# A change to a kernel

A Trainium2 kernel in raw Bass. Each change is traced through the code before it is run; then its result is given, and at the end why.

## The inputs

From the reference program:

~~~python
D_MODEL = 2048
BATCH = 1
SEQ = 256
DEPTH = 1
DEC_BATCH = 8
DEC_SEQ = 4
PAST_LEN = 256
PAGE_SIZE = 128
D_MIX = D_MODEL
CONV_CH = D_MIX // 2
CONV_W = 31
N_HEADS = 8
HEAD_DIM = (D_MIX - CONV_CH) // N_HEADS
ATT_W = N_HEADS * HEAD_DIM
ROT_DIM = HEAD_DIM // 4
ROPE_THETA = 500000.0
WINDOWS = (128, 512, 2048)
DILATIONS = (1, 4, 16)
Q_BLOCK = 128
WIN_MAX = max(WINDOWS)
ATT_SCALE = HEAD_DIM ** -0.5
IN_COLS = 2 * CONV_CH + 3 * ATT_W
N_ADA = 6
PEER_HEADS = 8
PEER_NKEYS = 128
PEER_DK = 128
PEER_TOPK = 16
N_EXPERTS = PEER_NKEYS * PEER_NKEYS
TOK_BLOCK = 128
EPS = 1e-6
kernel_name = 'hymba_conformer_dilated_peer_decode_step'
_drawn_inputs = setup_inputs
def setup_inputs(seed: int = 0) -> dict:
    key = jax.random.key(seed)
    ks = jax.random.split(key, 24)
    def nrm(k, shape, scale):
        return jax.random.normal(k, shape, jnp.float32) * scale
    lw = min(WIN_MAX, PAST_LEN)
    return {
        'x_prompt': nrm(ks[0], (BATCH, SEQ, D_MODEL), 1.0),
        'x_sample': nrm(ks[1], (DEC_BATCH, DEC_SEQ, D_MODEL), 1.0),
        'cache_k': nrm(ks[2], (DEPTH, DEC_BATCH, lw, N_HEADS, HEAD_DIM), 1.0),
        'cache_v': nrm(ks[3], (DEPTH, DEC_BATCH, lw, N_HEADS, HEAD_DIM), 1.0),
        'state_conv': nrm(ks[4], (DEPTH, DEC_BATCH, CONV_W - 1, CONV_CH), 0.5),
        'c_prompt': nrm(ks[5], (BATCH, D_MODEL), 1.0),
        'c_sample': nrm(ks[6], (DEC_BATCH, D_MODEL), 1.0),
        'w_ada': nrm(ks[7], (DEPTH, D_MODEL, N_ADA * D_MODEL), 0.1 * D_MODEL ** -0.5),
        'b_ada': nrm(ks[8], (DEPTH, N_ADA * D_MODEL), 0.01),
        'norm1_g': 1.0 + nrm(ks[9], (DEPTH, D_MODEL), 0.02),
        'w_in': nrm(ks[10], (DEPTH, D_MODEL, IN_COLS), D_MODEL ** -0.5),
        'conv_w': nrm(ks[11], (DEPTH, CONV_W, CONV_CH), CONV_W ** -0.5),
        'conv_b': nrm(ks[12], (DEPTH, CONV_CH), 0.01),
        'conv_ln_g': 1.0 + nrm(ks[13], (DEPTH, CONV_CH), 0.02),
        'conv_ln_b': nrm(ks[14], (DEPTH, CONV_CH), 0.01),
        'attn_out_g': 1.0 + nrm(ks[15], (DEPTH, N_HEADS, HEAD_DIM), 0.02),
        'w_out': nrm(ks[16], (DEPTH, D_MIX, D_MODEL), D_MIX ** -0.5),
        'norm2_g': 1.0 + nrm(ks[17], (DEPTH, D_MODEL), 0.02),
        'peer_wq': nrm(ks[18], (DEPTH, D_MODEL, PEER_HEADS * 2 * PEER_DK), D_MODEL ** -0.5),
        'peer_keys': nrm(ks[19], (DEPTH, PEER_HEADS, 2, PEER_NKEYS, PEER_DK), PEER_DK ** -0.5),
        'peer_u': nrm(ks[20], (DEPTH, N_EXPERTS, D_MODEL), D_MODEL ** -0.5),
        'peer_v': nrm(ks[21], (DEPTH, N_EXPERTS, D_MODEL), PEER_HEADS ** -0.5),
        'final_g': 1.0 + nrm(ks[22], (D_MODEL,), 0.02),
    }
def setup_inputs(seed=0):
    import zlib
    import numpy as np
    out = dict(_drawn_inputs(seed))
    spreads = {}
    factors = {'conv_b': 3.907,
     'conv_ln_g': 25.892,
     'conv_ln_b': 52.957,
     'final_g': 22.194,
     'attn_out_g': 18.397,
     'norm2_g': 14.639}
    for name, (base, spread) in spreads.items():
        noise = np.random.default_rng([zlib.crc32(name.encode()), seed]).standard_normal(out[name].shape)
        drawn = base * np.exp(spread * noise) if base else spread * noise
        out[name] = jnp.asarray(drawn.astype(out[name].dtype))
    for name, factor in factors.items():
        out[name] = (out[name] * factor).astype(out[name].dtype)
    return out
~~~

## The kernel

This version passes the check below. Parts that the changes do not touch are left out, as marked.

~~~python
from contextlib import ExitStack
import concourse.bass as bass
from concourse import mybir
F32 = mybir.dt.float32
F32R = mybir.dt.float32r
BF16 = mybir.dt.bfloat16
U32 = mybir.dt.uint32
ALU = mybir.AluOpType
ACT = mybir.ActivationFunctionType
AX_X = mybir.AxisListType.X
P = 128
D = 2048
KC = D // P
SEQ = 256
DB, DS = 8, 4
TS = DB * DS
T = SEQ + TS
# ... lines 18 to 24 left out
GW_P = HIST + SEQ
GW_S = HIST + DS
# ... lines 27 to 36 left out
ND = 208
NGT = T - ND
TBLKS = ND // TB
# ... lines 40 to 50 left out
ADA_TILES = N_ADA * D // 512
# ... lines 52 to 61 left out
Q_PEER = Q_WQ + KC // 2
CW = 32
# ... lines 64 to 84 stand in the diff
SILU_JOBS = 4
ADA_BESIDE = (0, 1, 0, 1, 0, 1, 0, 1, 0, 0)
# ... lines 87 to 98 left out
M_CP, M_NP, M_CS, M_NS, M_RC, M_RS, M_PERM = 0, 384, 768, 1056, 1344, 1632, 1920
M_N = M_PERM + P
# ... lines 101 to 106 stand in the diff
        return nc.alloc_sbuf_tensor_at(name, shape, dt, offset=offset)
    def sb(name, shape, dt=F32):
# ... lines 109 to 119 left out
    act_hl = sb("act_hl", [P, KC, 2, T], F32R)
    act_hi, act_lo = act_hl[:, :, 0, :], act_hl[:, :, 1, :]
    x_at = base[0]
# ... lines 123 to 127 left out
    rs_at = base[0]
# ... lines 129 to 133 left out
    tmp_s = sb("tmp_s", [P, 2, TS])
    small = sb("small", [P, 64])
    peer = base[0]
# ... lines 137 to 166 left out
    hF = at("hF", [P, KC, T], F32, zone + 27136)
# ... lines 168 to 192 left out
    gl_ahead = at("gl_ahead", [P, AHEAD, ND], F32, x_at)
    ahead_in = [at(f"ahead_in{k}", [P, UNIT], F32,
                   16512 + 4 * UNIT * k if k < 12 else peer + (24960, 29056, 59904, 89472)[k - 12]) for k in range(16)]
    ada_last = [at(f"ada_last{k}", [P, UNIT], F32, zone + (0 if k < 4 else 38400) + 4 * UNIT * k) for k in range(8)]
    w_first = [at(f"w_first{b}", [P, 2, 2, ND], F32R, peer + 3328 * b) for b in range(2)]
    w_rest = [at(f"w_rest{b}", [P, 2, 2, ND], F32R, peer + 6656 + 3328 * b) for b in range(PP - 1)]
    zs = [at(f"zs{b}", [P, 2, ND], F32, peer + 16640 + 1664 * b) for b in range(2)]
    gl = [at(f"gl{b}", [P, 2, ND], F32, peer + 19968 + 1664 * b) for b in range(2)]
    w_f = at("w_f", [P, 2, ND], F32, peer + 23296)
# ... lines 202 to 213 stand in the diff
    y_new = at("y_new", [P, KC, NGT], F32, peer + 76160)
    one1 = [at(f"one1_{b}", [P, 8, NK], F32, peer + 4096 * b) for b in range(2)]
    one2 = [at(f"one2_{b}", [P, 8, NK], F32, peer + 8192 + 4096 * b) for b in range(2)]
    stage = [at(f"stage{b}", [P, NK, TB], F32, peer + (51712, 16640)[b]) for b in range(2)]
    G_first = at("G_first", [P, 2, TBLKS, GI * TB], F32, peer + 76160)
    Gb = [at(f"Gb{b}", [P, TBLKS, GI * TB], F32, x_at + 6656 * b) for b in range(2)]
    i1T = at("i1T", [P, T], F32, mods_at)
    i2T = at("i2T", [P, T], F32, mods_at + 4 * T)
    gT = at("gT", [P, T], F32, mods_at + 8 * T)
    small_at = mods_at + 4 * N_ADA * KC * NC + 4 * V_CW
# ... lines 224 to 230 stand in the diff
    assert zone + 91264 <= nc.sbuf_usable_end
    ident, ones = consts[:, K_ID:K_ID + P], consts[:, K_ONE:K_ONE + P]
    iota = consts[:, K_IOTA:K_IOTA + NK]
    with ExitStack() as ctx:
        def sem(name):
            return ctx.enter_context(nc.semaphore(name))
        zb = ctx.enter_context(nc.psum_tensor("zb", [P, 4, 512], F32))
        vb = ctx.enter_context(nc.psum_tensor("vb", [P, 4, 512], F32))
# ... lines 239 to 330 left out
        w_hi_done = sem("w_hi_done")
        w_ready = sem("w_ready")
# ... lines 333 to 340 stand in the diff
        ug_in = [sem(f"ug_in{b}") for b in range(2)]
        vg_in = [sem(f"vg_in{b}") for b in range(2)]
        dots_done = sem("dots_done")
        hid_kept = sem("hid_kept")
# ... lines 345 to 360 left out
            return vb if isinstance(n, int) and (ADA_FIRST <= n < ADA_BEFORE or n >= ADA_BEFORE + ADA_MIXER) else zb
        def ahead_slot(u):
# ... lines 363 to 368 stand in the diff
            sp.wait_ge(lo_ready, 4 * q + s + 1)
            if isinstance(q, int) and q in tiles_before:
# ... lines 371 to 374 left out
        def split_hi(act, q, s):
# ... lines 376 to 381 left out
            act.activation(hi[s][:, :], raw[s][:, :], ACT.Copy).then_inc(hi_ready, 1)
        def split_lo(dve, q, s):
# ... lines 384 to 388 left out
            dve.tensor_tensor(lo[s][:, :], raw[s][:, :], hi[s][:, :].bitcast(F32), ALU.subtract) \
                .then_inc(lo_ready, 1)
        def open_unit(pe, q0, half, s, tile):
            if half == 0:
                pe.wait_ge(z_free, tile + s + 1)
            pe.wait_ge(lo_ready, 4 * (q0 + half) + s + 5)
            for j in range(8):
                k = 8 * half + j
# ... lines 397 to 415 left out
        def project(pe, q, parity, tile, after=None):
# ... lines 417 to 526 left out
        def _(pool):
            pool.memset(c_wide[:, :, :], 0.0).then_inc(zero_ready, 1)
            pool.wait_ge(x_in, 16)
            pool.tensor_tensor(sq[:, :, :], xT[:, :, :], xT[:, :, :], ALU.mult).then_inc(sq_ready, 1)
            pool.wait_ge(vecs_in, 16)
            pool.wait_ge(mods_ready, ADA_FIRST + 2)
            with pool.Fori(0, CT) as ct:
# ... lines 534 to 539 left out
                pool.tensor_tensor(out, window, taps, ALU.mult).then_inc(prod_step, 1)
                for k, n in enumerate((16, 8, 4, 2)):
                    pool.wait_ge(prod_step, 5 * ct + k + 1)
                    m = min(n, CONV_W - n)
                    pool.tensor_tensor(prod[:, :, 0:m], prod[:, :, 0:m], prod[:, :, n:n + m], ALU.add) \
                        .then_inc(prod_step, 1)
                pool.wait_ge(prod_step, 5 * ct + 5)
                pool.tensor_tensor(conv_y[:, bass.ds(ct, 1), SEQ:T].rearrange("p c t -> p t c"), prod[:, :, 0:1],
                                   prod[:, :, 1:2], ALU.add).then_inc(conv_s_done, 1)
                pool.wait_ge(conv_s_done, ct + 1)
            pool.wait_ge(z_half, CT)
            pool.dma_start(conv_out, glu[:, :, SEQ:GW]).then_inc(hist_out, 16)
# ... lines 552 to 572 left out
            for n in range(12, 32):
                if n in (12, 16):
# ... lines 575 to 577 left out
                    pool.tensor_copy(zq[:, :, :].rearrange("p h (b x) -> p h b x", x=ZB)[:, :, :, 0:DS],
                                     qkvT[:, 4 * g:4 * g + 4, SEQ:T].rearrange("p h (b s) -> p h b s", b=DB)) \
                        .then_inc(zq_ready, 1)
                load_cache(n)
            pool.wait_ge(prob_ready, len(JOBS))
# ... lines 583 to 595 stand in the diff
            def keep_block(blk):
                pool.wait_ge(g_copied, 2 * blk + 4)
# ... lines 598 to 600 left out
            for g in range(G_GROUPS):
                pool.wait_ge(g_ready, g + 1)
                for t in range(8 - ON_POOL, 8):
                    c = 8 * g + t
                    last = pool.tensor_scalar(one1[g % 2][:, t, :], iota, i1T[:, c:c + 1], gT[:, c:c + 1],
                                              ALU.is_equal, ALU.mult)
# ... lines 607 to 615 left out
            for t in range(2):
                gather(ug[t], u_rows, t, ug_in[t])
# ... lines 618 to 623 left out
            for g in range(1, NG - 1):
                if 2 <= g < NG - 2:
# ... lines 626 to 634 stand in the diff
                        if t + 2 < NGT:
                            pool.wait_ge(token_used, t + 1)
                            gather(vg[t % 2], v_rows, t + 2, vg_in[t % 2])
            pool.wait_ge(token_used, NGT)
# ... lines 639 to 643 left out
        def _(act):
# ... lines 645 to 670 left out
            def ada_out(n, b):
                act.wait_ge(row_turned, n + 1)
                act.wait_ge(ada_used, 8 * n + 8)
                rows = zb[:, b, :] if small_bank(n) is zb else vb[:, 1 + b, :]
                act.activation(ada_row[b][:, :], rows, ACT.Copy).then_inc(row_copied, 1)
            def first_tile(n, b):
                ada_out(n, b)
            def normed_hi(c, done, scale, shift):
# ... lines 679 to 684 left out
                act.activation(act_hi[:, 4 * c:4 * c + 4, :], hF[:, 4 * c:4 * c + 4, :], ACT.Copy).then_inc(h_hi, 1)
# ... lines 686 to 715 left out
            for j in range(12):
# ... lines 717 to 721 left out
                act.activation(qkvT[:, 2 * j:2 * j + 2, :], pair, ACT.Copy).then_inc(qkv_evac, 1)
# ... lines 723 to 738 left out
            def probs_out(n):
# ... lines 740 to 743 left out
                if sample:
# ... lines 745 to 747 left out
                    act.activation(pT[0:TS, 256:384], vb[0:TS, 2, 256:384], ACT.Copy).then_inc(pT_ready, 1)
                else:
                    act.activation(pT[:, :], vb[:, 2, 0:384], ACT.Copy).then_inc(pT_ready, 1)
            def attention_out(n):
                g, sample = JOBS[n]
                if sample:
                    act.wait_ge(o_rows, g + 1)
                    act.activation(o_row[:, :], vb[:, 3, 256:384], ACT.Copy).then_inc(o_rows_copied, 1)
# ... lines 756 to 760 left out
                else:
                    act.activation(oT[:, g, 0:SEQ], vb[:, 3, 0:256], ACT.Copy).then_inc(o_copied, 1)
# ... lines 763 to 768 left out
            for n in range(len(JOBS)):
# ... lines 770 to 788 left out
                if n == SILU_JOBS + 1:
                    act.wait_ge(ln_out, SILU_JOBS)
                    act.activation(act_hi[:, 0:CT, :], conv_y[:, :, :], ACT.Copy).then_inc(h_hi, 1)
# ... lines 792 to 806 left out
            for half in range(2):
                act.wait_ge(o_normed, half + 1)
                act.activation(act_hi[:, CT + 4 * half:CT + 4 * half + 4, :], oT[:, 4 * half:4 * half + 4, :], ACT.Copy) \
# ... lines 810 to 820 left out
            for j in range(KC // 2):
# ... lines 822 to 826 left out
                act.activation(hF[:, 2 * j:2 * j + 2, :], xT[:, 2 * j:2 * j + 2, :], ACT.Square).then_inc(sq_ready, 1)
# ... lines 828 to 832 left out
            root(vb[:, 0, 0:T], D, stat_ready, 2)
# ... lines 834 to 839 left out
            def score_copy(j):
# ... lines 841 to 843 left out
                act.activation(s_q[j % 2][:, :, :], vb[:, j % 2, :].rearrange("p (k d) -> p k d", k=4), ACT.Copy) \
                    .then_inc(s_copied, 1)
            for j in range(KC // 2):
                b = j % 2
                if j == 2:
# ... lines 849 to 861 stand in the diff
                    act.wait_ge(unit_used, 4 * Q_PEER + 4)
                if j == 1:
                    last_mods(ADA_LAST - 1)
                act.activation(qpT[:, 2 * j:2 * j + 2, :], zb[:, 2 * b:2 * b + 2, 0:T], ACT.Copy).then_inc(qp_copied, 1)
                if j >= 2:
                    score_copy(j - 2 if j == 2 else j - 1)
                if j == 2:
# ... lines 869 to 874 stand in the diff
                act.activation(g_exp[:, 0:hn, :], g_exp[:, 0:hn, :], ACT.Exp).then_inc(gate_out, 1)
            def picks_out(tt):
                t0, n = TOK_TILES[tt]
                act.wait_ge(picks_turned, tt + 1)
                for c, dst in enumerate((i1T, i2T, gT)):
                    act.activation(dst[:, t0:t0 + n], zb[:, 2, c * P:c * P + n], ACT.Copy) \
                        .then_inc(picks_copied, 1)
            def ahead_out(i):
# ... lines 883 to 888 stand in the diff
            for i in range(2, AHEAD_TOPK // 2):
                ahead_out(i)
# ... lines 891 to 900 left out
            def gate_block(blk, b, first):
                if not first:
                    act.wait_ge(g2_out[b], 8 * blk - 8 * b)
                for k in range(2):
                    g = 2 * blk + k
                    act.wait_ge(g_ready, g + 3)
                    rows = vb[:, 2 * k:2 * k + 2, :].rearrange("p a (t i) -> p (a t) i", t=4)
                    out = stage[b][:, :, 8 * k:8 * k + 8].rearrange("p i t -> p t i")
                    act.activation(out, rows, ACT.Copy)
                    kept = G_first[:, :, blk, :].rearrange("p b (i t) -> p b i t", t=TB)[:, :, :, 8 * k:8 * k + 8]
                    act.activation(kept, rows[:, :, 0:2 * GI].rearrange("p t (b i) -> p b i t", b=2), ACT.Copy) \
# ... lines 912 to 924 left out
            def round_w(e, pp, par):
                out = w_first[par] if pp == 0 else w_rest[pp - 1]
                act.wait_ge(w_mid, e + 1)
                act.activation(out[:, :, 0, :], w_f[:, :, :], ACT.Copy).then_inc(w_hi_done, 1)
            def weigh_hi(g, pp, par):
# ... lines 930 to 933 left out
                act.activation(out[:, :, 0, :], w_f[:, :, :], ACT.Copy).then_inc(w_hi_done, 1)
# ... lines 935 to 940 stand in the diff
                for i, t in enumerate(BATCH_ENDS):
# ... lines 942 to 944 left out
                    if i < 2 and n == token_unit(t) + 5:
                        act.wait_ge(ys_turned, i + 1)
                        act.activation(y_kept[i][:, :, :].rearrange("p k t -> p (k t)"), vb[:, 2, :], ACT.Copy) \
# ... lines 948 to 975 left out
            gelu(1)
# ... lines 977 to 984 stand in the diff
                quad_hi(Q_PEER + NK - 11 + c)
            def scaled(k):
                for c in range(4 * k, 4 * k + 4):
                    last = act.activation(fin[:, c, :], x2[:, c, :], ACT.Copy, scale=vecs[:, V_GF + c:V_GF + c + 1])
# ... lines 989 to 996 left out
            root(zb[:, 0, 0:T], D, stat_ready, 3)
# ... lines 998 to 1002 left out
        def _(pe):
# ... lines 1004 to 1013 left out
            def ada_quad(slots, n, b, part):
# ... lines 1015 to 1017 left out
                for s in range(4):
# ... lines 1019 to 1021 left out
                    for j in range(2):
                        k = 2 * u + j
                        rows = out[CW * (k % 4):CW * (k % 4) + CW, :]
                        done = pe.matmul(rows, c_wide[:, k, :], tile[:, 512 * j:512 * j + 512], start=(k < 4),
# ... lines 1026 to 1125 left out
            def mix_values(n, part):
# ... lines 1127 to 1149 left out
                if part:
# ... lines 1151 to 1155 left out
                    pe.transpose(vb[:, 3, 256:384], o_row[:, :], ident).then_inc(o_ready, 1)
# ... lines 1157 to 1223 left out
            for k in range(2):
                pe.matmul(vb[:, 0, 0:T], ones, hF[:, k, :], start=(k == 0), stop=False)
            pe.wait_ge(sq_ready, KC // 2 + 1)
            for k in range(KC - 2, KC):
                last = pe.matmul(vb[:, 0, 0:T], ones, hF[:, k, :], start=False, stop=(k == KC - 1))
# ... lines 1229 to 1234 left out
            def key_scores(j):
# ... lines 1236 to 1238 left out
                for hp in range(2 * j, 2 * j + 2):
# ... lines 1240 to 1243 left out
                    last = pe.matmul(vb[TS * (hp // 4):TS * (hp // 4) + TS, 3, NK * (hp % 4):NK * (hp % 4) + NK],
                                     qpT[:, hp, SEQ:T], keysT[:, hp, :], start=True, stop=True)
# ... lines 1246 to 1251 left out
            pe.wait_ge(h_split, 3)
            open_quad(pe, Q_WQ, 1, 2 * (CT + 12 + KC // 2))
# ... lines 1254 to 1274 stand in the diff
                q_pair(j)
                key_scores(j - 1)
            key_scores(KC // 2 - 1)
            def turn_picks(tt):
# ... lines 1279 to 1283 left out
                for c in range(3):
                    for g in range(groups):
                        rows = slice(n * g, n * g + n)
                        last = pe.matmul(zb[m * g:m * g + m, 2, c * P:c * P + n], picks[rows, c, 0:m],
                                         ident[rows, rows], start=True, stop=True)
                last.then_inc(picks_turned, 1)
            def ahead(c):
# ... lines 1291 to 1298 left out
                done = pe.matmul(zb[:, i % 2, 0:ND], ahead_in[ahead_slot(u)][:, P * (c % 8):P * (c % 8) + P],
                                 hF[:, k, 0:ND], start=(k == 0), stop=(k == KC - 1))
# ... lines 1301 to 1325 left out
            def u_quad(q, p, pp, n=None):
                for s in range(4):
# ... lines 1328 to 1331 left out
                    for j in range(8):
                        k = 8 * (s % 2) + j
                        w_h, w_l = hi[s][:, j * P:(j + 1) * P], lo[s][:, j * P:(j + 1) * P]
                        if k == KC - 1:
                            pe.matmul(zb[:, bank, 0:ND], w_l, act_hl[:, k, 0, 0:ND], start=False, stop=False)
                        last = pe.matmul(zb[:, bank, 0:2 * ND], w_h, act_hl[:, k, :, 0:ND], start=(k == 0), stop=(k == KC - 1))
                        if k < KC - 1:
                            last = pe.matmul(zb[:, bank, 0:ND], w_l, act_hl[:, k, 0, 0:ND], start=False, stop=False)
# ... lines 1340 to 1342 left out
            def v_blocks(q, c, par, bank, e0, e1):
                s = c % 4
                for e in range(e0, e1):
                    v_h, v_l = hi[s][:, P * e:P * e + P], lo[s][:, P * e:P * e + P]
                    w = w_first[par] if e < 2 else w_rest[e // 2 - 1]
                    if e == GI - 1:
                        pe.matmul(vb[:, bank, 0:ND], v_l, w[:, e % 2, 0, :], start=False, stop=False)
                    last = pe.matmul(vb[:, bank, 0:2 * ND], v_h, w[:, e % 2, :, :], start=(e == 0), stop=(e == GI - 1))
                    if e < GI - 1:
                        last = pe.matmul(vb[:, bank, 0:ND], v_l, w[:, e % 2, 0, :], start=False, stop=False)
                return last
            def v_unit(q, g, c, par):
# ... lines 1355 to 1373 stand in the diff
                    pe.wait_ge(ys_kept, t // TS)
                pe.wait_ge(w_col_ready, t + 1)
                pe.wait_ge(vg_in[b], 8 * (t - b) + 16)
                for j in range(4):
                    last = pe.matmul(vb[TS * j:TS * j + TS, 2, :], w_col[b][:, :], vg[b][:, 512 * j:512 * j + 512],
                                     start=(t % TS == 0), stop=(t in BATCH_ENDS))
                last.then_inc(token_used, 1)
            def turn_sums(i):
                pe.wait_ge(ys_copied, i + 1)
                for kk in range(4):
# ... lines 1384 to 1391 stand in the diff
                    if n == token_unit(t) + 4:
                        turn_sums(i)
# ... lines 1394 to 1438 left out
        def _(dve):
            steps = [0]
            def mark(ins):
                steps[0] += 1
                return ins.then_inc(dve_step, 1)
            def settle():
                dve.wait_ge(dve_step, steps[0])
# ... lines 1446 to 1488 left out
            def take_mods(n, b):
                dve.wait_ge(row_turned, n + 3)
                dve.tensor_tensor(mods[:, bass.ds(4 * n, 4), :],
                                  small_bank(n)[:, 3, 64 * b:64 * b + 4 * NC].rearrange("p (c r) -> p c r", c=4),
                                  vecs[:, bass.ds(V_ADA + 4 * n, 4)].unsqueeze(2).to_broadcast([P, 4, NC]),
                                  ALU.add).then_inc(mods_ready, 1)
# ... lines 1495 to 1539 left out
            def convolve(n0, n1):
                for n in range(n0, n1):
# ... lines 1542 to 1548 left out
                    else:
                        dve.wait_ge(conv_step, n - turn + 1)
                        dve.scalar_tensor_tensor(out, window, tap, out, ALU.mult, ALU.add).then_inc(conv_step, 1)
            for j in range(CT):
# ... lines 1553 to 1557 left out
                dve.tensor_tensor(row[:, :, HIST:GW_P], zb[:, 2 * b:2 * b + 1, 0:SEQ],
                                  sig[:, 0:SEQ].unsqueeze(1), ALU.mult).then_inc(z_half, 1)
# ... lines 1560 to 1569 left out
            def rope(head):
# ... lines 1571 to 1575 left out
                dve.tensor_tensor(r, vb[0:ROT, 0, 0:T], sin, ALU.mult).then_inc(rope_step, 1)
                dve.tensor_tensor(row, row, cos, ALU.mult).then_inc(rope_step, 1)
                dve.wait_ge(rope_step, 2 * head + 2)
                dve.tensor_tensor(row, row, r, ALU.add).then_inc(rope_done, 1)
# ... lines 1580 to 1595 left out
            def front(n):
# ... lines 1597 to 1601 left out
                dve.scalar_tensor_tensor(sc[n % 2][:, 0:width], vb[:, n % 2, 0:width], SCALE,
                                         masks[:, neg:neg + width], ALU.mult, ALU.add).then_inc(masked, 1)
# ... lines 1604 to 1633 left out
            for n in range(len(JOBS)):
# ... lines 1635 to 1644 left out
                if n == 1:
                    inverse_rms(2)
                    dve.tensor_tensor(conv_y[:, :, :], conv_y[:, :, :], over(rs[:, :], CT), ALU.mult).then_inc(ln_z, 1)
# ... lines 1648 to 1659 left out
            for half in range(2):
                split_lo(dve, Q_OUT + 1, half)
                dve.wait_ge(inv_spread, half + 1)
# ... lines 1663 to 1666 left out
            for half in range(2):
                dve.wait_ge(h_hi, 6 + half)
                dve.wait_ge(o_normed, 1 + half)
# ... lines 1670 to 1672 left out
            def residual(j, b, used):
# ... lines 1674 to 1688 left out
                dve.tensor_tensor(x, x, tmp_s[:, :, :], ALU.add).then_inc(x1_tile, 1)
# ... lines 1690 to 1692 left out
            with dve.Fori(1, KC // 4) as m:
                for b in range(2):
# ... lines 1695 to 1699 left out
                    dve.tensor_tensor(hF[:, 0:2, :], hF[:, 0:2, :], hF[:, bass.ds(2 * j - 2, 2), :], ALU.add) \
# ... lines 1701 to 1703 left out
            for c in range(4):
                ks = slice(4 * c, 4 * c + 4)
                mark(dve.tensor_tensor(hF[:, ks, :], xT[:, ks, :], over(rs[:, :], 4), ALU.mult))
                settle()
# ... lines 1708 to 1711 left out
            def best_rows(rows, src, k):
                for r, row in rows:
                    mark(dve.max(sv[:, row, 0:8], src[:, r, :]))
                settle()
                for r, row in rows:
# ... lines 1717 to 1720 left out
                for r, row in rows:
                    mark(dve.max(sv[:, row, 8:16], s_work[:, r, :]))
                settle()
                for r, row in rows:
                    mark(dve.max_index(si_u[:, row, 8:16], sv[:, row, 8:16], s_work[:, r, :]))
                settle()
# ... lines 1727 to 1729 left out
            for j in range(KC // 2):
                if j >= 3:
# ... lines 1732 to 1753 stand in the diff
                dve.sem_inc(z_free, 2)
            for j in range(KC // 2 - 2, KC // 2):
# ... lines 1756 to 1759 left out
            for tt, hn in enumerate(TOPK_HEADS):
# ... lines 1761 to 1763 left out
                mark(dve.tensor_tensor(cand[:, 0:hn, 0:16], first[:, :, 0:1].to_broadcast([P, hn, TOPK]), second, ALU.add))
                mark(dve.tensor_tensor(cand[:, 0:hn, 16:72].rearrange("n h (a b) -> n h a b", a=7),
                                       first[:, :, 1:8].unsqueeze(3).to_broadcast([P, hn, 7, 8]),
                                       second[:, :, 0:8].unsqueeze(2).to_broadcast([P, hn, 7, 8]), ALU.add))
                mark(dve.tensor_tensor(cand[:, 0:hn, 72:80], first[:, :, 8:16], second[:, :, 0:1].to_broadcast([P, hn, 8]),
                                       ALU.add))
                settle()
# ... lines 1771 to 1774 left out
                settle()
# ... lines 1776 to 1778 left out
                settle()
                for h in range(hn):
                    mark(dve.max(fv[:, h, 8:16], c_work[:, h, :]))
                settle()
                for h in range(hn):
                    mark(dve.max_index(fi3[:, h, 8:16], fv[:, h, 8:16], c_work[:, h, :]))
                dve.tensor_tensor(g_exp[:, 0:hn, :], fv[:, 0:hn, :], fv[:, 0:hn, 0:1].to_broadcast([P, hn, TOPK]),
                                  ALU.subtract).then_inc(gate_in, 1)
                settle()
# ... lines 1788 to 1790 left out
                settle()
                mark(dve.tensor_copy(f_t[:, 0:n], f_au[:, 0:n]))
                mark(dve.tensor_copy(f_r[:, 0:n], f_bu[:, 0:n]))
                settle()
                mark(dve.scalar_tensor_tensor(f_9[:, 0:n], f_t[:, 0:n], 9.0, f_r[:, 0:n], ALU.is_equal, ALU.mult))
                mark(dve.tensor_scalar(f_0[:, 0:n], f_t[:, 0:n], 1.0, 0.0, ALU.subtract, ALU.max))
# ... lines 1797 to 1821 left out
                dve.tensor_tensor(picks[:, 2, 0:hn * TOPK].rearrange("n (h k) -> n h k", h=hn), g_exp[:, 0:hn, :],
                                  small[:, H:H + hn].unsqueeze(2).to_broadcast([P, hn, TOPK]), ALU.mult) \
                    .then_inc(picks_ready, 1)
            dve.wait_ge(mods_ready, ADA_TILES + 2)
            mark(dve.tensor_scalar(m_g5[:, :, :], m_g5[:, :, :], 1.0, None, ALU.add))
            dve.wait_ge(picks_copied, 3 * 3)
            mark(dve.scalar_tensor_tensor(e_f[:, :], i1T[:, ND:T], float(NK), i2T[:, ND:T], ALU.mult, ALU.add))
            settle()
            dve.tensor_copy(idx[:, :], e_f[:, :]).then_inc(idx_ready, 1)
            for g in range(G_GROUPS):
                b = g % 2
                dve.wait_ge(g_ready, g + 1)
                for t in range(8 - ON_POOL):
                    c = 8 * g + t
                    dve.tensor_scalar(one1[b][:, t, :], iota, i1T[:, c:c + 1], gT[:, c:c + 1], ALU.is_equal, ALU.mult)
                dve.tensor_tensor(one2[b][:, :, :], over(iota, 8),
                                  i2T[:, 8 * g:8 * g + 8].unsqueeze(2).to_broadcast([P, 8, NK]),
                                  ALU.is_equal).then_inc(one_ready, 1)
            def add_halves(q, p, pp):
                b = pp % 2
                dve.wait_ge(unit_used, 4 * q + 8)
                halves = zb[:, 2 * b:2 * b + 2, 0:2 * ND].rearrange("p e (h t) -> p e t h", h=2)
                dve.tensor_reduce(zs[b][:, :, :], halves, AX_X, ALU.add).then_inc(z_sum, 1)
            def weigh(e, pp, par, gates_wait):
# ... lines 1846 to 1858 left out
                dve.tensor_tensor(w_f[:, :, :].rearrange("p e (b t) -> p e b t", t=TB),
                                  values.rearrange("p e (b t) -> p e b t", t=TB), gates, ALU.mult).then_inc(w_mid, 1)
            def weigh_lo(e, pp, par):
                out = w_first[par] if pp == 0 else w_rest[pp - 1]
                dve.wait_ge(w_hi_done, e + 1)
# ... lines 1864 to 1879 stand in the diff
                    dve.wait_ge(token_used, t - 1)
                dve.tensor_scalar(w_col[t % 2][:, :], iota[:, 0:TS], consts[:, K_IOTA + t % TS:K_IOTA + t % TS + 1],
                                  w_s[:, t:t + 1], ALU.is_equal, ALU.mult).then_inc(w_col_ready, 1)
            def residual_gathered():
                dve.wait_ge(ys_turned, 3)
                dve.wait_ge(x1_in, 16)
                for j in range(4):
                    out = y_new[:, 4 * j:4 * j + 4, :]
                    for i, n in enumerate((TS, SEQ - ND - TS)):
# ... lines 1889 to 1898 stand in the diff
                mark(dve.tensor_tensor(x2[:, :, ND:T], x2[:, :, ND:T], y_new[:, :, :], ALU.add))
            def beside(n):
# ... lines 1901 to 1909 stand in the diff
                    dve.wait_ge(hid_gelu, i + 1)
                    dve.tensor_tensor(w_s[:, 8 * i:8 * i + 8], hid_s[:, 8 * i:8 * i + 8],
                                      gT[:, ND + 8 * i:ND + 8 * i + 8], ALU.mult).then_inc(w_s_ready, 1)
                for t in tokens_at(n + 2):
                    column(t)
                if n == token_unit(NGT - 1) + 14:
                    residual_gathered()
                if LAST_QUADS <= n < LAST_QUADS + 8:
                    k = 2 * (n - LAST_QUADS)
                    mark(dve.tensor_tensor(acc[:, k:k + 2, 0, :], acc[:, k:k + 2, 0, :], acc[:, k:k + 2, 1, :], ALU.add))
                if n >= LAST_QUADS + 8:
                    settle()
                    for k in range(4 * (n - LAST_QUADS - 8), 4 * (n - LAST_QUADS - 7)):
                        mark(dve.scalar_tensor_tensor(x2[:, k, 0:ND], acc[:, k, 0, :], m_g5[:, k, 0:1], x2[:, k, 0:ND],
                                                      ALU.mult, ALU.add))
# ... lines 1925 to 1933 left out
            def add_sums(q, g, c):
                dve.wait_ge(unit_used, 4 * q + c % 4 + 5)
                dve.tensor_tensor(acc[:, c, :, :], acc[:, c, :, :],
                                  vb[:, c % 2, 0:2 * ND].rearrange("p (h t) -> p h t", h=2), ALU.add).then_inc(vb_free, 1)
# ... lines 1938 to 1976 left out
            for c in range(KC):
# ... lines 1978 to 1991 left out
                if c in (9, 13):
# ... lines 1993 to 1996 left out
                    dve.tensor_tensor(sq[:, k, :], sq[:, k, :], sq[:, k + 1, :], ALU.add).then_inc(sq_added, 1)
            inverse_rms(5)
            for k in range(4):
                dve.wait_ge(fin_scaled, k + 1)
                rows = fin[:, 4 * k:4 * k + 4, :]
                dve.tensor_tensor(rows, rows, over(rs[:, :], 4), ALU.mult).then_inc(y_ready, 1)
_OUTS = [("y", (P, KC, T)), ("k", (P, H, T)), ("v", (P, H, T)), ("conv", (P, CT, GW - SEQ))]
def kernel(**a):
# ... lines 2005 to 2008 left out
    def channels(x, *rest):
# ... lines 2010 to 2026 left out
    for at, v in ((V_G1, a["norm1_g"]), (V_G2, a["norm2_g"]), (V_GF, a["final_g"]), (V_LNG, a["conv_ln_g"]),
                  (V_LNB, a["conv_ln_b"]), (V_CB, a["conv_b"]), (V_AG, a["attn_out_g"]), (V_ADA, b_ada)):
# ... lines 2029 to 2082 left out
~~~

## The check

Each version is built for the chip and then run in the instruction-level simulator with its race detector on. The run must end, and the outputs must be finite and agree with the reference within bounds. A version can fail by a data race, a semaphore race, a deadlock, NaN or inf, wrong values, a read of memory that it has not written, or a refusal by the build. The simulator fills memory that was never written with NaN and refuses most reads of bytes that still belong to an earlier tile.

## Change 1, to the kernel above

~~~diff
--- before.py
+++ after.py
@@ -64,21 +64,21 @@
 KV_PAIRS = 3 * H // 2
 G_GROUPS = ND // 8
 AHEAD_BESIDE_G = KC * (AHEAD - AHEAD_TOPK)
-NR = 64
-NT = NGT - NR
-ROWS = 2 * NR
+ROW_LEAD = 5
 BATCH_ENDS = (TS - 1, 2 * TS - 1, NGT - 1)
 def chunk_unit(c):
-    return 53 * c // 48 - 8
+    return 53 * (2 * c + 1) // 48 - 8
 def token_unit(t):
     return 42 + 21 * t // 5 + 6 * (t // TS)
 LAST_QUADS = 32 * (NG - 3) - 12
 def chunks_at(n):
-    return [c for c in range(4 * NGT) if chunk_unit(c) == n]
+    return [c for c in range(2 * NGT) if chunk_unit(c) == n]
+def rows_at(n):
+    return [c for c in range(2 * NGT) if chunk_unit(c) - ROW_LEAD == n]
 def tokens_at(n):
     return [t for t in range(NGT) if token_unit(t) == n]
 def batches_at(n, delay):
-    return [i for i in range(NGT // 8) if chunk_unit(32 * i + 31) + delay == n]
+    return [i for i in range(NGT // 8) if chunk_unit(16 * i + 15) + delay == n]
 ON_POOL = 2
 ZB = TS + DS
 JOBS = [(0, 0), (0, 1), (1, 0), (2, 0), (3, 0), (1, 1), (4, 0), (5, 0), (6, 0), (7, 0)]
@@ -101,6 +101,7 @@
 def layer_kernel(nc, xT_d, cT_d, glu0_d, w_ada_d, w_in_d, w_out_d, w_q_d, keys_d, u_d, v_d, u_rows, v_rows, ck_d, cv_d,
                  vecs_d, consts_d, masks_d, y_d, k_out, v_out, conv_out):
     spill_d = nc.dram_tensor("x1_spill", [P, KC * T], F32).ap()
+    h_rows_d = nc.dram_tensor("h_rows", [NGT, D], F32).ap()
     gates_d = nc.dram_tensor("gates", [TBLKS, P, NK * TB], F32).ap()
     base = [16512]
     def at(name, shape, dt, offset):
@@ -202,12 +203,8 @@
     acc = at("acc", [P, KC, 2, ND], F32, peer + 24960)
     ug = [at(f"ug{b}", [P, D], F32, peer + 51584 + 8192 * b) for b in range(2)]
     vg = [at(f"vg{b}", [P, D], F32, peer + 76160 + 8192 * b) for b in range(2)]
-    h_rows = [at(f"h_rows{b}", [ROWS, 2, 512], F32R, (x_at + 14336, peer + 67968)[b]) for b in range(2)]
-    h_tail = at("h_tail", [P, 512], F32R, peer + 72064)
-    twice = at("twice", [P, KC, 2, NT], F32, peer + 74112)
-    pick = at("pick", [ROWS, NR], F32R, peer + 96768)
-    pick_tail = at("pick_tail", [P, 4, NT], F32R, peer + 97024)
-    lo_rows = at("lo_rows", [P, 1], F32, peer + 97280)
+    h_rows = [at(f"h_rows{b}", [NGT, 2, 512], F32, (x_at + 14336, peer + 67968)[b]) for b in range(2)]
+    h_wide = [at(f"h_wide{b}", [P, 1024], F32, (x_at + 14336, peer + 67968)[b]) for b in range(2)]
     ys = at("ys", [P, 512], F32, peer + 74112)
     y_kept = [at(f"y_kept{b}", [P, 4, P], F32, peer + 92544 + 2048 * b) for b in range(2)]
     x2 = at("x2", [P, KC, T], F32, peer + 51584)
@@ -224,7 +221,7 @@
     idx = at("idx", [P, NGT], U32, small_at)
     hid_s = at("hid_s", [P, NGT], F32, small_at + 384)
     w_s = at("w_s", [P, NGT], F32, small_at + 768)
-    hid_4 = at("hid_4", [P, 64], F32, rs_at)
+    hid_2 = at("hid_2", [P, 32], F32, rs_at)
     w_col = [at(f"w_col{b}", [P, TS], F32, rs_at + 256 + 128 * b) for b in range(2)]
     e_f = at("e_f", [P, NGT], F32, rs_at + 512)
     fin = at("fin", [P, KC, T], F32, x_at)
@@ -333,8 +330,8 @@
         vb_free = sem("vb_free")
         hs_turned = sem("hs_turned")
         hs_copied = sem("hs_copied")
-        hs_split = sem("hs_split")
-        twice_ready = sem("twice_ready")
+        rows_out = sem("rows_out")
+        row_in = [sem(f"row_in{r}") for r in range(2)]
         spread = sem("spread")
         ys_kept = sem("ys_kept")
         idx_ready = sem("idx_ready")
@@ -363,6 +360,9 @@
             if u >= 2 * AHEAD - 4:
                 return 12 + u % 4
             return u if u < 4 else (8 if (u - 4) % 8 < 4 else 4) + u % 4
+        def h_row(c):
+            k = 8 * (c % 2)
+            return act_hl[0:1, k:k + 8, :, ND:ND + 64].bitcast(F32).rearrange("p k h d -> p (k h) d")
         def over(ap, n):
             return ap.unsqueeze(1).to_broadcast([ap.shape[0], n, ap.shape[1]])
         def load(sp, q, s, dst_src):
@@ -583,13 +583,20 @@
             pool.dma_start(keysT[:, :, :], keys_d).then_inc(keys_in, 16)
             pool.wait_ge(h_split, 3)
             pool.dma_start(spill_d, xT[:, :, :].rearrange("p k t -> p (k t)")).then_inc(spilled, 16)
-            pool.wait_ge(hs_turned, 1)
-            pool.tensor_copy(twice[:, :, :, :], hF[:, :, ND + NR:T].unsqueeze(2).to_broadcast([P, KC, 2, NT])) \
-                .then_inc(twice_ready, 1)
+            for b in range(2):
+                pool.wait_ge(hs_copied, b + 1)
+                pool.dma_start(h_rows_d[:, 1024 * b:1024 * b + 1024],
+                               h_rows[b][:, :, :].rearrange("t j d -> t (j d)")).then_inc(rows_out, 16)
             def gather(dst, rows_d, t, done):
                 pool.indirect_dma_start(out=dst[:, :], out_offset=None, in_=rows_d,
                                         in_offset=bass.IndirectOffsetOnAxis(ap=idx[:, t:t + 1], axis=0)) \
                     .then_inc(done, 16)
+            def spread_half(c):
+                t, j = c // 2, c % 2
+                pool.wait_ge(row_in[j], 16 * t + 16)
+                if c >= 2:
+                    pool.wait_ge(dots_done, c - 1)
+                pool.partition_broadcast(h_wide[j][:, :], h_row(c), channels=P).then_inc(spread, 1)
             def load_gates(g):
                 src = gates_d[:, :, GI * TB * g:GI * TB * (g + 1)].rearrange("b p x -> p b x")
                 pool.dma_start(Gb[g % 2][:, :, :], src).then_inc(gates_in[g % 2], 16)
@@ -626,9 +633,11 @@
                     pool.wait_ge(w_ready, PP * g + PP)
                     load_gates(g + 2)
                 for n in range(32 * (g - 2), 32 * (g - 1)):
+                    for c in chunks_at(n + 2):
+                        spread_half(c)
                     for c in chunks_at(n):
-                        t = c // 4
-                        if c % 4 == 3 and t + 2 < NGT:
+                        t = c // 2
+                        if c % 2 and t + 2 < NGT:
                             pool.wait_ge(dots_done, c + 1)
                             gather(ug[t % 2], u_rows, t + 2, ug_in[t % 2])
                     for t in tokens_at(n):
@@ -849,13 +858,8 @@
                     act.wait_ge(spilled, 16)
                     act.wait_ge(hs_turned, 1)
                     for b2 in range(2):
-                        act.activation(h_rows[b2][:, :, :], vb[:, 2 * b2:2 * b2 + 2, :], ACT.Copy).then_inc(hs_copied, 1)
-                    for r in (0, NR):
-                        last = act.activation(pick[r:r + NR, :], ident[r:r + NR, r:r + NR], ACT.Copy)
-                    last.then_inc(hs_copied, 1)
-                if j == 3:
-                    act.wait_ge(hs_turned, 2)
-                    act.activation(h_tail[:, :], vb[:, 2, :], ACT.Copy).then_inc(hs_copied, 1)
+                        act.activation(h_rows[b2][:, :, :], vb[0:NGT, 2 * b2:2 * b2 + 2, :], ACT.Copy) \
+                            .then_inc(hs_copied, 1)
                 if j < KC // 2 - 1:
                     next_hi(Q_WQ, j)
                 else:
@@ -869,6 +873,11 @@
                     score_copy(1)
             score_copy(KC // 2 - 1)
             act.activation(s_s[:, :, :], vb[:, 3, :].rearrange("p (k d) -> p k d", k=4), ACT.Copy).then_inc(s_copied, 1)
+            def row_load(c):
+                t, j = c // 2, c % 2
+                if t:
+                    act.wait_ge(spread, c - 1)
+                act.dma_start(h_row(c), h_rows_d[t:t + 1, 1024 * j:1024 * j + 1024].rearrange("t (k d) -> t k d", d=64))                     .then_inc(row_in[j], 16)
             def gate_exp(tt):
                 hn = TOPK_HEADS[tt]
                 act.wait_ge(gate_in, tt + 1)
@@ -883,6 +892,9 @@
                 act.wait_ge(ahead_used, 2 * i + 2)
                 act.activation(gl_ahead[:, i, :], zb[:, i % 2, 0:ND], ACT.Gelu).then_inc(ahead_gelu, 1)
             act.wait_ge(spilled, 16)
+            act.wait_ge(rows_out, 32)
+            for c in range(2):
+                row_load(c)
             for i in range(2):
                 ahead_out(i)
             gate_exp(0)
@@ -935,6 +947,8 @@
             def keep_sums():
                 act.activation(ys[:, :], vb[:, 2, :], ACT.Copy).then_inc(ys_copied, 1)
             def beside(n):
+                for c in rows_at(n):
+                    row_load(c)
                 for i in batches_at(n, 3):
                     act.wait_ge(hid_kept, i + 1)
                     act.activation(hid_s[:, 8 * i:8 * i + 8], hid_s[:, 8 * i:8 * i + 8], ACT.Gelu).then_inc(hid_gelu, 1)
@@ -977,8 +991,12 @@
             for c in range(7, 11):
                 quad_hi(Q_PEER + c)
             round_w(2 * PP + 1, 1, 0)
+            for c in range(2, 4):
+                row_load(c)
             u_quad(Q_PEER + 10, 2, 2, 0)
+            row_load(4)
             u_quad(Q_PEER + 11, 2, 3, 0)
+            row_load(5)
             for g in range(2, NG - 1):
                 body(g, g % 2)
             for c in range(2):
@@ -1254,21 +1272,12 @@
             pe.wait_ge(h_ready, 8)
             pe.wait_ge(mods_ready, ADA_TILES + 2)
             for k in range(KC):
-                for r in (0, NR):
-                    last = pe.matmul(vb[r:r + NR, k // 4, P * (k % 4):P * (k % 4) + P], hF[:, k, ND:ND + NR], ident,
-                                     start=True, stop=True)
+                last = pe.matmul(vb[0:NGT, k // 4, P * (k % 4):P * (k % 4) + P], hF[:, k, ND:T], ident,
+                                 start=True, stop=True)
             last.then_inc(hs_turned, 1)
-            def turn_tail():
-                pe.wait_ge(twice_ready, 1)
-                for k in range(KC):
-                    j, kk = k // 4, k % 4
-                    last = pe.matmul(vb[2 * NT * j:2 * NT * j + 2 * NT, 2, P * kk:P * kk + P],
-                                     twice[:, k, :, :].rearrange("p s t -> p (s t)"), ident, start=True, stop=True)
-                last.then_inc(hs_turned, 1)
             pe.wait_ge(keys_in, 16)
             q_pair(2)
-            pe.wait_ge(hs_split, 2)
-            turn_tail()
+            pe.wait_ge(hs_copied, 2)
             key_scores(0)
             key_scores(1)
             for j in range(3, KC // 2):
@@ -1355,19 +1364,6 @@
                 pe.wait_ge(vb_free, KC * g + c + 1)
                 pe.wait_ge(lo_ready, 4 * q + c % 4 + 5)
                 v_blocks(q, c, par, c % 2, 0, GI).then_inc(unit_used, 1)
-            def spread_row(c):
-                if c == 0:
-                    pe.wait_ge(hs_copied, 3)
-                else:
-                    pe.wait_ge(dots_done, c)
-                t, j = c // 4, c % 4
-                if t < NR:
-                    one, rows = pick[:, t:t + 1], h_rows[j // 2][:, j % 2, :]
-                else:
-                    if c == 4 * NR:
-                        pe.wait_ge(hs_split, 3)
-                    one, rows = pick_tail[:, j, t - NR:t - NR + 1], h_tail[:, :]
-                pe.matmul(vb[:, 3, :], one.to_broadcast([P, P]), rows, start=True, stop=True).then_inc(spread, 1)
             def value_token(t):
                 b = t % 2
                 if t and t % TS == 0:
@@ -1384,8 +1380,6 @@
                     last = pe.transpose(vb[:, 2, P * kk:P * kk + P], ys[:, P * kk:P * kk + P], ident)
                 last.then_inc(ys_turned, 1)
             def beside(n):
-                for c in chunks_at(n):
-                    spread_row(c)
                 for t in tokens_at(n):
                     value_token(t)
                 for i, t in enumerate(BATCH_ENDS):
@@ -1732,22 +1726,6 @@
                     best_keys(j - 3 if j == 3 else j - 2)
                 if j == 3:
                     best_keys(1)
-                if j == 2:
-                    for b2 in range(2):
-                        dve.wait_ge(hs_copied, b2 + 1)
-                        rest = h_rows[b2][NR:ROWS, :, :]
-                        dve.tensor_tensor(rest, vb[NR:ROWS, 2 * b2:2 * b2 + 2, :], rest.bitcast(F32), ALU.subtract) \
-                            .then_inc(hs_split, 1)
-                    sides = ident.rearrange("p (j s t) -> p s j t", j=4, s=2)
-                    mark(dve.tensor_tensor(pick_tail[:, :, :], sides[:, 1], sides[:, 0], ALU.subtract))
-                    settle()
-                    mark(dve.tensor_reduce(lo_rows[:, :], pick_tail[:, :, :].bitcast(F32).rearrange("p j t -> p (j t)"),
-                                           AX_X, ALU.max))
-                if j == 3:
-                    settle()
-                    dve.wait_ge(hs_copied, 4)
-                    dve.scalar_tensor_tensor(h_tail[:, :], vb[:, 2, :], lo_rows[:, 0:1], h_tail[:, :].bitcast(F32),
-                                             ALU.mult, ALU.subtract).then_inc(hs_split, 1)
                 if j < KC // 2 - 1:
                     next_lo(Q_WQ, j)
                 dve.wait_ge(qp_copied, j + 1)
@@ -1864,16 +1842,16 @@
                 dve.tensor_tensor(out[:, :, 1, :], w_f[:, :, :], out[:, :, 0, :].bitcast(F32), ALU.subtract) \
                     .then_inc(w_ready, 1)
             def dot(c):
-                t, j = c // 4, c % 4
+                t, j = c // 2, c % 2
                 b = t % 2
                 if j == 0:
                     dve.wait_ge(ug_in[b], 8 * (t - b) + 16)
-                if c >= 64 and c % 32 == 0:
-                    dve.wait_ge(hid_kept, c // 32 - 1)
+                if c >= 32 and c % 16 == 0:
+                    dve.wait_ge(hid_kept, c // 16 - 1)
                 dve.wait_ge(spread, c + 1)
-                u = ug[b][:, 512 * j:512 * j + 512]
-                dve.tensor_tensor_reduce(u, u, vb[:, 3, :], 1.0, 0.0, ALU.mult, ALU.add, hid_4[:, c % 64:c % 64 + 1]) \
-                    .then_inc(dots_done, 1)
+                u = ug[b][:, 1024 * j:1024 * j + 1024]
+                dve.tensor_tensor_reduce(u, u, h_wide[j][:, :], 1.0, 0.0, ALU.mult, ALU.add,
+                                         hid_2[:, c % 32:c % 32 + 1]).then_inc(dots_done, 1)
             def column(t):
                 dve.wait_ge(w_s_ready, t // 8 + 1)
                 if t >= 2:
@@ -1889,10 +1867,11 @@
                         mark(dve.tensor_tensor(out[:, :, TS * i:TS * i + n], y_kept[i][:, :, TS * j:TS * j + n],
                                                m_g5[:, 4 * j:4 * j + 4, 0:1].to_broadcast([P, 4, n]), ALU.mult))
                     last = vb[:, 2, :].rearrange("p (k t) -> p k t", k=4)
-                    for i, y in enumerate((y_kept[1][:, :, TS * j + NT:TS * j + TS], last[:, :, TS * j:TS * j + NT])):
+                    half = NGT - 2 * TS
+                    for i, y in enumerate((y_kept[1][:, :, TS * j + half:TS * j + TS], last[:, :, TS * j:TS * j + half])):
                         gate = m_g5[:, 4 * j:4 * j + 4, 1 + DB // 2 * i:1 + DB // 2 * i + DB // 2]
-                        at_t = SEQ - ND + NT * i
-                        mark(dve.tensor_tensor(out[:, :, at_t:at_t + NT].rearrange("p k (b s) -> p k b s", s=DS),
+                        at_t = SEQ - ND + half * i
+                        mark(dve.tensor_tensor(out[:, :, at_t:at_t + half].rearrange("p k (b s) -> p k b s", s=DS),
                                                y.rearrange("p k (b s) -> p k b s", s=DS),
                                                gate.unsqueeze(3).to_broadcast([P, 4, DB // 2, DS]), ALU.mult))
                 settle()
@@ -1901,9 +1880,9 @@
                 for c in chunks_at(n):
                     dot(c)
                 for i in batches_at(n, 0):
-                    dve.wait_ge(dots_done, 32 * i + 32)
+                    dve.wait_ge(dots_done, 16 * i + 16)
                     dve.tensor_reduce(hid_s[:, 8 * i:8 * i + 8],
-                                      hid_4[:, 32 * (i % 2):32 * (i % 2) + 32].rearrange("p (t j) -> p t j", j=4),
+                                      hid_2[:, 16 * (i % 2):16 * (i % 2) + 16].rearrange("p (t j) -> p t j", j=2),
                                       AX_X, ALU.add) \
                         .then_inc(hid_kept, 1)
                 for i in batches_at(n, 6):
~~~

### Trace

**Step 1. Hunks in order.**
- Constants: `NR`, `NT`, `ROWS` go; `ROW_LEAD = 5` comes; `chunk_unit` now serves 160 half-row chunks instead of 320 quarter rows; `rows_at` is new; `batches_at` uses `16 * i + 15`.
- `h_rows_d`: DRAM [80, 2048].
- Tiles: `h_rows` becomes [80, 2, 512] F32; `h_wide` [128, 1024] sits on the same two addresses; four tiles go.
- `hid_4` [P, 64] becomes `hid_2` [P, 32].
- Semaphores: `hs_split`, `twice_ready` go; `rows_out`, `row_in[2]` come.
- `h_row(c)`: partition 0 of `act_hl`, columns 208 to 271.
- Pool: two stores to `h_rows_d`, `spread_half`, new gather conditions.
- ACT: two copies out of `vb`, then `row_load` at several places.
- PE: transposes of M = 80; `turn_tail` and `spread_row` go.
- DVE: hi/lo splitting goes; `dot` reads `h_wide`; the batch reduce takes 2 halves; `residual_gathered` uses `half`.

**Step 2. Transposes and copy out.** `vb[0:NGT, k // 4, ...]` with `hF[:, k, ND:T]` gives M = 80, N = 128, 16 products, four per bank. Each has `start=True`, which clears written-bits in its bank but leaves the data, as the Trainium skill's PSUM page states; nothing accumulates afterwards, so all four stay readable. ACT waits `hs_turned` 1 and copies banks 0–1, then 2–3, 80 partitions. Row t holds channel 128k + p in order.

Could PE overwrite a bank first? `q_pair(2)` writes `zb`, and `key_scores(0)`, the first to write `vb`, follows `pe.wait_ge(hs_copied, 2)`. ACT needs `spilled`, which Pool issues after `h_split` 3 and before its own `hs_copied` wait. No cycle is seen there.

**Step 3. Removed waits.** `hs_split` had waits in PE only, both gone. `hs_copied` 3 and 4 were waited on in `spread_row` and the DVE's j == 3 block, both removed. `hs_turned` 2 had a wait on ACT, removed with `turn_tail`. `settle` counts marks, so removed marks leave it consistent. Nothing printed still waits for a count that is no longer reached.

**Step 4. The rows through DRAM.** Pool's two stores wait `hs_copied` 1 and 2 and add 16 each to `rows_out`. Can 32 be met by parts? The only printed wait is `act.wait_ge(rows_out, 32)`, the full total, so both have landed. That wait also covers the reuse of `h_rows[b]` as `h_wide[b]`: Pool writes `h_wide` only after `row_in`, incremented by a DMA that ACT issued after `rows_out` 32.

**Step 5. Bytes of `h_row`.** `act_hl[0:1, k:k+8, :, 208:272]` has 8·2·64 = 1024 elements; T = 288, so the columns are in bounds. k and h merge because k steps 2T and h steps T. The DMA source is viewed as [1, 16, 64], matching.

Who still reads those columns? The query projections cover all T. ACT passed `unit_used` 4·Q_PEER + 4, which equals 4·(Q_PEER − 1) + 8, the whole last query quad. Later `u_quad` reads only `0:ND`, that is 0 to 207. The load writes bytes nobody needs any more.

**Step 6. Semaphores per slot.** `row_load(c)` with t ≥ 1 waits `spread` c − 1, so chunk c − 2, the previous user of the same half, has been read. c = 2 waits 1, c = 81 waits 80, c = 159 waits 158. Therefore only one load per `row_in[j]` is in flight, and `16 * t + 16` is met only by load t's full count. The DMA page's warning about two DMAs sharing one semaphore does not bite.

**Step 7. Reuse of `h_wide`.** Pool waits `dots_done` c − 1 for c ≥ 2, so dot c − 2 is finished with that buffer. DVE waits `spread` c + 1 before dot c. Both directions are ordered. The broadcast reads partition 0 and writes all 128, but its input comes from a DMA it waited on, not from the preceding Pool instruction, so the GPSIMD page's cross-core hazard is absent.

**Step 8. Coverage of chunks.** `chunk_unit`: c = 0 gives −7, 1: −5, 2: −3, 3: −1, 4: 1, 5: 4, 6: 6, 80: 169, 159: 344. Pool's g starts at 1, so n starts at −32, and chunk 0 is spread at n = −9. The old schedule had chunk 0 at −8, so DVE's `beside` already reaches −8.

ACT's `rows_at` places c = 4 at n = −4, c = 5 at −1, c = 6 at 1 and c = 159 at 339. Loads 0 to 5 are explicit. Would one be issued twice? `body(g, ...)` starts at g = 2, and n = 0 is the natural first unit there; the call to ACT's `beside` is left out, so this rests on the explicit placement agreeing with `rows_at`, which it does.

**Step 9. Deadlock across the four queues.** First trips: loads 0 and 1 wait for nothing but `rows_out`. Pool spreads 0 and 1 with no dot needed. Loads 2 and 3 wait `spread` 1 and 2, met by those. Pool at n = −5 spreads chunk 2 (`dots_done` 1), then waits `dots_done` 2 for `gather(ug[0], t = 2)`. DVE's dots 0 and 1 at −7 and −5 need only spreads 1 and 2 and the first gather. Load 4 waits `spread` 3, which needs dot 0; load 5 waits `spread` 4, which needs dot 1. ACT stands after units −5 and −1 respectively by then.

Middle: load 80 is issued at n = 164 and waits for spread 78. That chunk has unit 53·157 // 48 − 8 = 165, so Pool spreads it at n = 163. Pool may first wait for tokens up to n = 162 and dots up to that unit. ACT thus trails two-unit-old work of PE and DVE, not future work. Last: load 159 at 339 waits spread 157, whose chunk is at 53·315 // 48 − 8 = 339, spread at Pool n = 337. Same margin. ACT's exact lookahead inside `body` is left out, but a wait on units already passed gives no cycle in the printed lines.

**Step 10. Dot and batch.** `ug` and `h_wide` are both [128, 1024] F32 from partition 0, so there is no quadrant mismatch. Columns c % 32: at c = 32 DVE waits `hid_kept` 1, batch 0's reduce; at c = 144, `hid_kept` 8. Batch i reads 16 columns as 8 tokens by 2, after `dots_done` 16i + 16. `hid_2` ends at byte 128 of `rs_at`, below `w_col` at 256. The gather into `ug[t % 2]` follows dot 2t + 1. Products use unsplit fp32, so accuracy does not fall.

**Step 11. Space.** `h_wide[0]` is x_at + 14336 for 4096 bytes, above `Gb`'s end at 13312; `h_wide[1]` ends at peer + 72064, below `ys` at 74112. `ug[1]` ends at 67968 exactly. `x2` and `fin` overlap later; the printed Pool wait `token_used` NGT precedes the tail and implies all dots, although the reload itself is left out. `half` = 80 − 64 = 16, the old `NT`.

**Step 12. Legality.** `partition_broadcast` takes a [1, 16, 64] input for a [128, 1024] output, both SBUF, on Pool. The element counts agree; the Trainium skill does not say whether that instruction needs equal ranks. That remains the one unproved point, a possible build refusal.

**Step 13. Weighing.** No race, lost count or wrong index was found. The riskiest new access is the load over `act_hl`'s tail columns while PE still uses the tile; `0:ND` in `u_quad` and the `unit_used` wait close it. A pass is forecast, with the broadcast's operand shape and the unseen ACT body as the residue.

Verdict before the run: it passes the check (chance of passing: 76 in 100).

### Result

The version passed the check. It also gave the right result on a Trainium2 chip.

## Why change 1 passed

A near version failed with a data race:

~~~text
RaceCondition: Serialization hazard (Pool instruction with Q7 core 2 reading SBUF partitions 32-47 then Pool instruction with Q7 core 0 reading SBUF partitions 32-47): the earlier instruction completes at semaphore $220 >= 16 and engine Pool has only waited for $220 >= 0 when the current instruction issues; two Q7 cores both reading, or both writing, the same 16 SBUF partitions at the same time can corrupt data and hang the Pool engine (seen on trn2 hardware). Make the Pool engine wait for the earlier instruction's completion before it issues the current one.
Earlier instruction:
[cut]
~~~

From that version to this one (the hunks that bear on the fault; 7 others are left out):

~~~diff
--- before.py
+++ after.py
@@ -361,6 +361,7 @@
                 return 12 + u % 4
             return u if u < 4 else (8 if (u - 4) % 8 < 4 else 4) + u % 4
-        def h_row(t):
-            return act_hl[32 * (t % 4):32 * (t % 4) + 1, :, :, ND:ND + 64].bitcast(F32)
+        def h_row(c):
+            k = 8 * (c % 2)
+            return act_hl[0:1, k:k + 8, :, ND:ND + 64].bitcast(F32).rearrange("p k h d -> p (k h) d")
         def over(ap, n):
             return ap.unsqueeze(1).to_broadcast([ap.shape[0], n, ap.shape[1]])
@@ -593,9 +594,8 @@
             def spread_half(c):
                 t, j = c // 2, c % 2
-                pool.wait_ge(row_in[t % 4], 16 * (t // 4) + 16)
+                pool.wait_ge(row_in[j], 16 * t + 16)
                 if c >= 2:
                     pool.wait_ge(dots_done, c - 1)
-                pool.partition_broadcast(h_wide[j][:, :], h_row(t)[:, 8 * j:8 * j + 8].rearrange("p k h d -> p (k h) d"),
-                                         channels=P).then_inc(spread, 1)
+                pool.partition_broadcast(h_wide[j][:, :], h_row(c), channels=P).then_inc(spread, 1)
             def load_gates(g):
                 src = gates_d[:, :, GI * TB * g:GI * TB * (g + 1)].rearrange("b p x -> p b x")
~~~

The delicate place is `pool.partition_broadcast(h_wide[j][:, :], h_row(c), channels=P)`, which Pool issues among gathers whose completion it does not wait for before the broadcast. It holds because `return act_hl[0:1, k:k + 8, :, ND:ND + 64].bitcast(F32)...` starts at partition 0, so Q7 core 0 reads the row, as it reads partitions 0–15 in any Pool operand that starts at 0. Alternating halves select channel blocks `k = 8 * (c % 2)`, not partitions.

The near version used `act_hl[32 * (t % 4):32 * (t % 4) + 1, ...]`. Cores are counted from an operand's start, so for `t % 4 == 1` core 0 reads partitions 32–47, while an earlier operand starting at 0 has core 2 there. That is the message's pair: core 2, then core 0, unordered on $220. The printed message is cut before naming the instructions; the later one is likely that broadcast, the earlier likely a gather reading `idx`, since its semaphore adds 16 and Pool does not wait for it.

The deciding rule comes from the message, together with the counting of cores from an operand's start partition: two cores may not both read the same 16 partitions unordered. The GPSIMD page warns only of one core reading what another wrote.

The trace in hindsight. The forecast was right, but three steps carry slips that do not touch the verdict. Step 1 says that four tiles go; the diff removes five: `h_tail`, `twice`, `pick`, `pick_tail` and `lo_rows`. Step 9 gives the chunk numbers 78 and 157 as the `spread` values, where the counts waited for are 79 and 158, and its "Same margin" is wrong: Pool's spread stands one unit before load 80 (163 against 164) and two units before load 159 (337 against 339). Step 10 calls `ug` [128, 1024]; the tile is [128, 2048], and the dot reads a 1024-wide half of it. Steps 6 and 7 support the handoffs: load c waits `spread` c − 1, and a broadcast waits `dots_done` c − 1. Step 7 noticed that the broadcast "reads partition 0" but tested only a read after a Pool write; it never asked which core reads those partitions beside an unfinished Pool read, the risk that the near run shows. The result settles step 12's doubt about the operand shape. Steps 8 and 9 rested partly on the left-out ACT `body`, and step 11 on the unseen `x2` reload; the run ended with right values.

To carry over. When a change adds a Pool instruction whose SBUF operand starts away from partition 0, map its Q7 cores from that start and compare them with earlier Pool operands not yet waited for, reads against reads included.
